# A change to a kernel

A Trainium2 kernel in Tile. Each change is traced through the code before it is run; then its result is given, and at the end why.

## The inputs

From the reference program:

~~~python
D_MODEL = 1024
BATCH = 1
SEQ = 1024
DEPTH = 1
GRID_W = 64
NA_WIDTH = D_MODEL // 2
NA_HEADS = 8
NA_HEAD_DIM = NA_WIDTH // NA_HEADS
WIN_ROWS_MAX = 8
WIN_COLS = 16
POOL_WIDTH = D_MODEL - NA_WIDTH
POOL_WINDOWS = (2, 4, 8, 16)
POOL_GROUPS = len(POOL_WINDOWS)
POOL_GROUP_DIM = POOL_WIDTH // POOL_GROUPS
MIX_WIDTH = NA_WIDTH + POOL_WIDTH
IN_WIDTH = 3 * NA_WIDTH + POOL_WIDTH
D_FF = -(-8 * D_MODEL // (3 * 256)) * 256
EPS = 1e-6
kernel_name = "hybrid_neighbourhood_attn_multiscale_pool_block"
_drawn_inputs = setup_inputs
def setup_inputs(seed: int = 0) -> dict:
    key = jax.random.key(seed)
    ks = jax.random.split(key, 14)
    f32 = jnp.float32
    nrm = lambda k, shape, fan_in: jax.random.normal(k, shape, f32) * fan_in ** -0.5
    gain = lambda k, shape: 1.0 + 0.02 * jax.random.normal(k, shape, f32)
    return {
        "x": jax.random.normal(ks[0], (BATCH, SEQ, D_MODEL), f32),
        "norm1_g": gain(ks[1], (DEPTH, D_MODEL)),
        "w_in": nrm(ks[2], (DEPTH, D_MODEL, IN_WIDTH), D_MODEL),
        "q_norm_g": gain(ks[3], (DEPTH, NA_HEAD_DIM)),
        "k_norm_g": gain(ks[4], (DEPTH, NA_HEAD_DIM)),
        "rpb": 0.1 * jax.random.normal(ks[5], (DEPTH, NA_HEADS, 2 * WIN_ROWS_MAX - 1, 2 * WIN_COLS - 1), f32),
        "w_pool": nrm(ks[6], (DEPTH, POOL_GROUPS, POOL_GROUP_DIM, POOL_GROUP_DIM), POOL_GROUP_DIM),
        "pool_scale": gain(ks[7], (DEPTH, POOL_WIDTH)),
        "w_out": nrm(ks[8], (DEPTH, MIX_WIDTH, D_MODEL), MIX_WIDTH),
        "norm2_g": gain(ks[9], (DEPTH, D_MODEL)),
        "w_gate": nrm(ks[10], (DEPTH, D_MODEL, D_FF), D_MODEL),
        "w_up": nrm(ks[11], (DEPTH, D_MODEL, D_FF), D_MODEL),
        "w_down": nrm(ks[12], (DEPTH, D_FF, D_MODEL), D_FF),
    }
def setup_inputs(seed=0):
    import zlib
    import numpy as np
    out = dict(_drawn_inputs(seed))
    spreads = {}
    factors = {'norm1_g': 4.401,
     'q_norm_g': 8.0,
     'k_norm_g': 8.0,
     'rpb': 17.868,
     'pool_scale': 4.978,
     'norm2_g': 12.57}
    for name, (base, spread) in spreads.items():
        noise = np.random.default_rng([zlib.crc32(name.encode()), seed]).standard_normal(out[name].shape)
        drawn = base * np.exp(spread * noise) if base else spread * noise
        out[name] = __import__('jax').numpy.asarray(drawn.astype(out[name].dtype))
    for name, factor in factors.items():
        out[name] = (out[name] * factor).astype(out[name].dtype)
    return out
~~~

## The kernel

This version passes the check below. Parts that the changes do not touch are left out, as marked.

~~~python
from contextlib import ExitStack
from functools import partial
import concourse.bass as bass
import concourse.tile as tile
from concourse import mybir
from concourse._compat import with_exitstack
from concourse.masks import make_identity
F32 = mybir.dt.float32
F32R = mybir.dt.float32r
AF = mybir.ActivationFunctionType
ALU = mybir.AluOpType
AX = mybir.AxisListType
PSUM = bass.MemoryType.PSUM
P = 128
DM = 1024
T = 1024
KC = DM // P
NT = T // P
NPAIR = 4
HD = 64
DFF = 2816
NFC = DFF // P
EPS = 1e-6
NEG = -1.0e30
BIG = 3.0e38
CG0 = [0, 1, 3, 4]
COLPAT = [0, 1, 1, 2]
RQ = [[0, 1], [0, 1, 2], [1, 2, 3], [2, 3]]
KE = 2
W0 = 42
KSS = 6
WARM = 17
CYC = [3, 3, 3, 4, 4, 4, 4, 4, 4, 4, 4, 5, 5, 5, 4, 4]
R0 = 22
FIRST = [3, 3, 4, 4, 4, 4, 4, 4, 4, 4, 4]
CYC3 = CYC
WCYC = [1] + [2] * 10 + [3]
POOL_W = [2, 4, 8, 16]
DGROUPS = [3, 4, 4]
NPF = NFC // 2
EARLY = 4
RING = 10
SLOTS = 45
LEADP = 3
@with_exitstack
def hybrid_block(ctx, tc, xT, xt, w1, wu, rpbx, wpool, wout, wgu, wd, g2, sm, out):
    nc = tc.nc
    cp = ctx.enter_context(tc.tile_pool(name="cp", bufs=1))
    dp = ctx.enter_context(tc.tile_pool(name="dp", bufs=1, space=bass.MemoryType.DRAM))
    yd = [dp.tile([P, T], F32, name=f"yd_{g}") for g in range(4)]
    sp = ctx.enter_context(tc.tile_pool(name="sp", bufs=SLOTS))
    tq_ = ExitStack()
    tq = tq_.enter_context(tc.tile_pool(name="tq", bufs=3))
    mmp = ctx.enter_context(tc.tile_pool(name="mmp", bufs=3, space=PSUM))
    stp = ctx.enter_context(tc.tile_pool(name="stp", bufs=4, space=PSUM))
    pop = ctx.enter_context(tc.tile_pool(name="pop", bufs=1, space=PSUM))
    def slot(dt, name, shape=None):
        return sp.tile(shape or [P, 1024], dt, tag="t4", name=name)
    def touch(a):
        nc.gpsimd.memset(a.bitcast(F32)[:, 0:1], 0.0)
    def bank(pool, name):
        return pool.tile([P, 512], F32, tag="b", name=name)
    sm_sb = cp.tile([P, 14], F32, name="sm_sb")
    g1_sb, psc_sb, gqk = sm_sb[:, 0:8], sm_sb[:, 8:12], sm_sb[:, 12:14]
    qscale = cp.tile([P, 1], F32, name="qscale")
    ident = cp.tile([P, P], F32, name="ident")
    make_identity(nc, ident)
    vx = cp.tile([P, NT], F32, name="vx")
    evx = cp.tile([P, NT], F32, name="evx")
    rstd = cp.tile([P, NT], F32, name="rstd")
    pin = pin_act = pin_dve = False
    def mm(*a, **k):
        i = nc.tensor.matmul(*a, **k)
        if pin:
            tc.keep_in_program_order(i)
    def tr(*a):
        i = nc.tensor.transpose(*a)
        if pin:
            tc.keep_in_program_order(i)
    def rsqrt(pool, y, v, n, nm):
        a = pool.tile([P, max(n, 16)], F32, name=f"rsq_{nm}", tag=f"rsq{n}")[:, :n]
        keep(nc.scalar.activation(a, v, AF.Ln))
        keep(nc.scalar.activation(y, a, AF.Exp, scale=-0.5))
        keepd(nc.vector.tensor_tensor(out=a, in0=y, in1=y, op=ALU.mult))
        keepd(nc.vector.scalar_tensor_tensor(out=a, in0=a, scalar=-0.5, in1=v, op0=ALU.mult, op1=ALU.mult))
        keepd(nc.vector.scalar_tensor_tensor(out=y, in0=a, scalar=1.5, in1=y, op0=ALU.add, op1=ALU.mult))
    def keep(i):
        if pin_act:
            tc.keep_in_program_order(i)
    def keepd(i):
        if pin_dve:
            tc.keep_in_program_order(i)
    def split(h, l, src):
        keep(nc.scalar.copy(h, src))
        keepd(nc.vector.tensor_tensor(out=l, in0=src, in1=h.bitcast(F32), op=ALU.subtract))
    raws = {}
    def fetch(key, src, shape, mk=None):
        name = "raw_" + "_".join(str(i) for i in key)
        raws[key] = mk(name) if mk else slot(F32, name, shape)
        nc.sync.dma_start(out=raws[key], in_=src)
    def cook(key, h, l):
        split(h, l, raws.pop(key))
    def mm3(ps, lh, ll, rh, rl, start, stop):
        mm(ps, lh, rh, start=start, stop=False)
        mm(ps, lh, rl, start=False, stop=False)
        mm(ps, ll, rh, start=False, stop=stop)
    xh, xl = [], []
    wp_h, wp_l = {}, {}
    def fetch_w1(p, kk):
        fetch(("w1", p, kk), w1[p, :, 2 * kk : 2 * kk + 2, :], [P, 2, 384])
    def fetch_first():
        w = slot(F32, "raw_w1_0_0", [P, 2, 384])
        x = slot(F32, "raw_x_0")
        raws["w1", 0, 0], raws["x", 0] = w, x
        nc.sync.dma_start(out=x[:, :512], in_=xT[0][:, :512])
        nc.sync.dma_start(out=w[:, 0], in_=w1[0, :, 0, :])
        nc.scalar.dma_start(out=sm_sb, in_=sm)
        nc.sync.dma_start(out=x[:, 512:], in_=xT[0][:, 512:])
        nc.sync.dma_start(out=w[:, 1], in_=w1[0, :, 1, :])
    def cook_w1_(p, kk):
# ... lines 121 to 125 left out
        if p == kk == 0:
            raw = raws.pop(("w1", 0, 0))
            yield
            split(hs[:, 0], ls[:, 0], raw[:, 0])
            yield
            split(hs[:, 1], ls[:, 1], raw[:, 1])
        else:
            cook(("w1", p, kk), hs, ls)
    def cook_w1(p, kk):
        for _ in cook_w1_(p, kk):
            pass
    def cook_x_(k):
        raw = raws.pop(("x", k))
        h = slot(F32R, f"xh_{k}")
        l = slot(F32R, f"xl_{k}")
        n = 512 if k == 0 else T
        for c in range(0, T, n):
            cs = slice(c, c + n)
            keep(nc.scalar.activation(h[:, cs], raw[:, cs], AF.Copy, scale=g1_sb[:, k : k + 1]))
            nc.vector.scalar_tensor_tensor(
                out=l[:, cs],
                in0=raw[:, cs],
                scalar=g1_sb[:, k : k + 1],
                in1=h[:, cs].bitcast(F32),
                op0=ALU.mult,
                op1=ALU.subtract,
            )
            yield
        xh.append(h)
        xl.append(l)
    def cook_x(k):
        for _ in cook_x_(k):
            pass
    kT, qT, vn, vs = {}, {}, {}, {}
    def proj_mm(p, t, ps, k):
        mm3(
            ps[:, :384],
            xh[k][:, t * P : t * P + P],
            xl[k][:, t * P : t * P + P],
            wp_h[p, k],
            wp_l[p, k],
            k == 0,
            k == KC - 1,
        )
    def proj_pass(p, t, ps, k, i):
        ts_ = slice(t * P, t * P + P)
        mm(
            ps[:, :384],
            (xl if i == 2 else xh)[k][:, ts_],
            (wp_l if i == 1 else wp_h)[p, k],
            start=k == 0 and i == 0,
            stop=k == KC - 1 and i == 2,
        )
    def proj_alloc(p):
        qh = slot(F32R, f"qh_{p}")
        ql = slot(F32R, f"ql_{p}")
        kh = slot(F32R, f"kh_{p}")
        kl = slot(F32R, f"kl_{p}")
        vnh = slot(F32R, f"vnh_{p}", [P, NT, P])
        vnl = slot(F32R, f"vnl_{p}", [P, NT, P])
        kT[p], qT[p], vn[p] = (kh, kl), (qh, ql), (vnh, vnl)
        for a in (qh, ql, kh, kl, vnh[:, 0], vnl[:, 0]):
            touch(a)
    qks = {}
    y8s = {}
    def proj_stats(p, tt, pss, mid=None):
        v8 = tq.tile([P, 8], F32, name=f"v8_{p}_{tt}", tag="v8")
        y8 = tq.tile([P, 8], F32, name=f"y8_{p}_{tt}", tag="y8")
        y8s[p, tt] = y8
        for i, ps in enumerate(pss):
            t = 2 * tt + i
            sq = tq.tile([P, 256], F32, name=f"sq_{p}_{t}", tag="sq", bufs=2)
            keep(nc.scalar.activation(sq, ps[:, :256], AF.Square))
            s4 = tq.tile([P, 4], F32, name=f"s4_{p}_{t}", tag="s4")
            keepd(
                nc.vector.tensor_reduce(
                    out=s4, in_=sq.rearrange("p (h d) -> p h d", d=HD), axis=AX.X, op=ALU.add
                )
            )
            keepd(
                nc.vector.tensor_scalar(
                    out=v8[:, 4 * i : 4 * i + 4],
                    in0=s4,
                    scalar1=1.0 / HD,
                    scalar2=evx[:, t : t + 1],
                    op0=ALU.mult,
                    op1=ALU.add,
                )
            )
        if mid:
            mid(p, 2 * tt, pss)
        rsqrt(tq, y8, v8, 8, f"q{p}_{tt}")
    def new_qn(p, t):
        return tq.tile([P, 256], F32, name=f"qn_{p}_{t}", tag="qn", bufs=5)
    def take(p, t, ps):
        qn = new_qn(p, t)
        nc.scalar.copy(qn, ps[:, :256])
        proj_vals(p, t, [ps])
        return qn
    def proj_norm(p, tt, pss):
        y8 = y8s.pop((p, tt))
        qk = []
        for i, ps in enumerate(pss):
            qn = new_qn(p, 2 * tt + i) if p == 0 else ps
            keepd(
                nc.vector.tensor_tensor(
                    out=qn.rearrange("p (h d) -> p h d", d=HD),
                    in0=ps[:, :256].rearrange("p (h d) -> p h d", d=HD),
                    in1=y8[:, 4 * i : 4 * i + 4].unsqueeze(2).to_broadcast([P, 4, HD]),
                    op=ALU.mult,
                )
            )
            qk.append(qn)
        qks[p, tt] = qk
    def proj_vals(p, t0, pss):
        vnh, vnl = vn[p]
        for t, ps in enumerate(pss, t0):
            keep(nc.scalar.activation(vnh[:, t, :], ps[:, 256:384], AF.Copy, scale=rstd[:, t : t + 1]))
            keepd(
                nc.vector.scalar_tensor_tensor(
                    out=vnl[:, t, :],
                    in0=ps[:, 256:384],
                    scalar=rstd[:, t : t + 1],
                    in1=vnh[:, t, :].bitcast(F32),
                    op0=ALU.mult,
                    op1=ALU.subtract,
                )
            )
    def proj_evac_a(p, tt, pss):
        proj_stats(p, tt, pss)
        proj_norm(p, tt, pss)
    def proj_evac_b(p, tt, pool=stp):
        (kh, kl), (qh, ql) = kT[p], qT[p]
        qk = qks.pop((p, tt))
        pt = bank(pool, f"qkt_{p}_{tt}")
        for s in range(2):
            for i in range(2):
                tr(
                    pt[:, s * 256 + i * P : s * 256 + i * P + P], qk[i][:, s * P : s * P + P], ident
                )
        c = slice(tt * 256, tt * 256 + 256)
        qo = [a.rearrange("p (h b q i) -> p h q b i", h=2, b=4, q=2)[:, tt // 2, tt % 2] for a in (qh, ql)]
        qi = pt[:, 0:256].rearrange("p (b i) -> p b i", b=4)
        keep(nc.scalar.activation(qo[0], qi, AF.Copy, scale=qscale))
        keepd(
            nc.vector.scalar_tensor_tensor(
                out=qo[1], in0=qi, scalar=qscale, in1=qo[0].bitcast(F32), op0=ALU.mult, op1=ALU.subtract
            )
        )
        split(kh[:, c], kl[:, c], pt[:, 256:512])
    def proj_shift(p):
        vs[p] = tuple(slot(F32R, f"vs{n}_{p}", [P, 2, 4, P]) for n in "hl")
        for nat, sh in zip(vn[p], vs[p]):
            n4 = nat.bitcast(F32).rearrange("p (r c) n -> p r c n", c=2)
            s4 = sh.bitcast(F32)
            nc.sync.dma_start(out=s4[0:96, 0], in_=n4[32:128, :, 0, :])
            nc.sync.dma_start(out=s4[96:128, 0], in_=n4[0:32, :, 1, :])
            nc.sync.dma_start(out=s4[0:32, 1], in_=n4[96:128, :, 0, :])
            nc.sync.dma_start(out=s4[32:128, 1], in_=n4[0:96, :, 1, :])
    mixf = {}
    wps = []
    def u_pool(up, hook):
        ones = up.tile([P, P], F32, name="ones", bufs=1)
        nc.gpsimd.memset(ones, 1.0)
        edge = up.tile([P, 4, 16], F32, name="edge", bufs=1)
        for g, w in enumerate(POOL_W):
            h = w // 2
            for t in range(h):
# ... lines 294 to 297 left out
        for half in range(2):
            ps = bank(stp, f"rb_{half}")
            dg = up.tile([P, 4, P], F32, name=f"dg_{half}", tag="dg", bufs=1)
            for i in range(4):
                t = 4 * half + i
                nc.vector.tensor_scalar(
                    out=dg[:, i], in0=ident, scalar1=rstd[:, t : t + 1], scalar2=None, op0=ALU.mult
                )
            mm(ps, ones, dg.rearrange("p i n -> p (i n)"), start=True, stop=True)
            nc.vector.tensor_copy(rb[:, half * 512 : half * 512 + 512], ps)
        us = {}
        def u_mm(g):
            wh, wl = wus[g]
            u = up.tile([P, T + 32], F32, name=f"u_{g}", tag="u")
            us[g] = u
            nc.gpsimd.memset(u[:, 0:16], 0.0)
            nc.gpsimd.memset(u[:, T + 16 : T + 32], 0.0)
            uv = u[:, 16 : 16 + T].rearrange("p (r k c e) -> p r c k e", r=4, k=4, c=8)
            rv = rb.rearrange("p (r c k e) -> p r c k e", r=4, c=8, k=4)
            for half in range(2):
                ps = bank(mmp, f"pu_{g}_{half}")
                hs = slice(half * 512, half * 512 + 512)
                for k in range(KC):
                    mm3(ps, wh[:, k], wl[:, k], xh[k][:, hs], xl[k][:, hs], k == 0, k == KC - 1)
                pv = ps.rearrange("p (r c k e) -> p r c k e", r=2, c=8, k=4)
                for i in range(2):
                    R = 2 * half + i
                    nc.vector.tensor_tensor(out=uv[:, R], in0=pv[:, i], in1=rv[:, R], op=ALU.mult)
                if g == half == 0:
                    hook()
        def u_win(g):
            u = us[g]
            w = POOL_W[g]
            hw = w // 2
            cur = u
            step = 1
            while step < w:
                nx = up.tile([P, T + 32], F32, name=f"pw_{g}_{step}", tag="pw")
                m = step // 2
                lo, hi = (1, T + 32) if step == 1 else (step, T + 32 - step)
                if step == 1:
                    a, c = cur[:, 0 : T + 31], cur[:, 1 : T + 32]
                else:
                    a, c = cur[:, lo - m : hi - m], cur[:, lo + m : hi + m]
                nc.vector.tensor_tensor(out=nx[:, lo:hi], in0=a, in1=c, op=ALU.add)
                cur = nx
                step *= 2
            o = 16
            nc.vector.tensor_tensor(
                out=cur[:, o : o + hw], in0=cur[:, o : o + hw], in1=edge[:, g, 0:hw], op=ALU.mult
            )
            if hw > 1:
                e0 = o + T - hw + 1
                nc.vector.tensor_tensor(
                    out=cur[:, e0 : e0 + hw - 1],
                    in0=cur[:, e0 : e0 + hw - 1],
                    in1=edge[:, g, 9 : 8 + hw],
                    op=ALU.mult,
                )
            d = slot(F32, f"d_{g}")
            dh = slot(F32R, f"dh_{g}")
            dl = slot(F32R, f"dl_{g}")
            nc.vector.scalar_tensor_tensor(
                out=d, in0=cur[:, o : o + T], scalar=1.0 / w, in1=u[:, o : o + T], op0=ALU.mult, op1=ALU.subtract
            )
            split(dh, dl, d)
            y = slot(F32, f"y_{g}")
            yv = y.rearrange("p (r c k e) -> p r k c e", r=4, c=8, k=4)
            wph, wpl = wps[0][:, g], wps[1][:, g]
            for half in range(2):
                ps = bank((stp, pop)[half], f"py_{g}_{half}")
                hs = slice(half * 512, half * 512 + 512)
                mm3(ps, wph, wpl, dh[:, hs], dl[:, hs], True, True)
                pv = ps.rearrange("p (r k c e) -> p r k c e", r=2, k=4, c=8)
                for i in range(2):
                    nc.scalar.activation(
                        yv[:, 2 * half + i], pv[:, i], AF.Copy, scale=psc_sb[:, g : g + 1]
                    )
            nc.sync.dma_start(out=yd[g], in_=y)
        for g in range(4):
# ... lines 378 to 380 left out
            if g < 3:
                cook_wu(g + 1)
            u_mm(g)
            if g:
                u_win(g - 1)
                cook_w1(1, g - 1)
        cook_w1(1, 3)
        return u_win
    wus = {}
    def fetch_wu(g):
        fetch(("wu", g), wu[g], [P, KC, P])
    def cook_wu(g):
        wus[g] = (slot(F32R, f"wuh_{g}", [P, KC, P]), slot(F32R, f"wul_{g}", [P, KC, P]))
        cook(("wu", g), *wus[g])
    su = ExitStack()
    up = su.enter_context(tc.tile_pool(name="up", bufs=2))
    fetch_first()
    warm = slot(F32R, "warm", [P, 256])
    nc.vector.memset(warm.bitcast(F32), 0.0)
    ps = bank(stp, "warm_ps")
    for _ in range(WARM):
        mm(ps[:, :256], warm[:, :P], warm, start=True, stop=True)
    for i in range(4):
# ... lines 404 to 406 left out
        fetch(("x", 2 * i + 1), xT[2 * i + 1], [P, T])
    for t in range(NT):
        fetch(("xt", t), xt[t], None)
    fetch_wu(0)
    fetch(("wp",), wpool, [P, 4, P])
    pin_act = True
    for i in range(4):
        if i:
            cook_w1(0, i)
            cook_x(2 * i)
        else:
            g = cook_w1_(0, 0)
            next(g)
            for _ in cook_x_(0):
                next(g, None)
        cook_x(2 * i + 1)
    ssx = cp.tile([P, NT], F32, name="ssx")
    for t in range(NT):
        raw = raws.pop(("xt", t))
        keep(nc.scalar.activation(raw, raw, AF.Square, accum_out=ssx[:, t : t + 1]))
    pin_act = False
    fetch_wu(1)
    proj_alloc(0)
    cook_wu(0)
    pj = [bank(pl, f"pj_0_{t}") for t, pl in enumerate((mmp, mmp, mmp, stp, stp, pop, stp, stp))]
    pin = True
    for k in range(KC):
        ts = range(8 if k < KE else 6)
        for h in ((0, 1, 2),) if k > 1 else ((0, 1), (2,)) if k else ((0,), (1,), (2,)):
            for t in ts:
                for i in h:
                    proj_pass(0, t, pj[t], k, i)
        if k == KSS:
            nc.vector.tensor_scalar(
                out=vx, in0=ssx, scalar1=1.0 / DM, scalar2=EPS, op0=ALU.mult, op1=ALU.add
            )
            nc.vector.tensor_scalar(out=evx, in0=vx, scalar1=EPS, scalar2=None, op0=ALU.mult)
            rsqrt(tq, rstd, vx, NT, "x")
            nc.vector.scalar_tensor_tensor(
                out=qscale, in0=gqk[:, 0:1], scalar=-(HD**-0.5), in1=gqk[:, 1:2], op0=ALU.mult, op1=ALU.mult
            )
    pin_act = pin_dve = True
    def pair(tt):
        pss = pj[2 * tt : 2 * tt + 2]
        proj_stats(0, tt, pss, proj_vals)
        proj_norm(0, tt, pss)
    def turn(tt):
        proj_evac_b(0, tt, (mmp, mmp, pop, stp)[tt])
    pair(0)
    pair(1)
    for k in range(KE, KC):
        proj_mm(0, 6, pj[6], k)
    turn(0)
    pair(2)
    for k in range(KE, KC):
        if k == 5:
            turn(1)
        proj_mm(0, 7, pj[7], k)
    turn(2)
    pair(3)
    pin = pin_act = pin_dve = False
    wp_hl = slot(F32R, "wp_hl", [P, 2, 4, P])
    wps += [wp_hl[:, 0], wp_hl[:, 1]]
    cook(("wp",), *wps)
    u_win = u_pool(up, lambda: turn(3))
    def attn_alloc(p):
        mf = slot(F32, f"mixf_{p}")
        mixf[p] = mf
        touch(mf)
        proj_shift(p)
    nbs = {}
    def load_bias(p, b):
        for H in range(2):
            if b == 2:
                nbs[p, 2, H] = nbs[p, 1, H]
                continue
            nb = ap.tile([P, 2, 384], F32, name=f"nb_{p}_{b}_{H}", tag="nb", bufs=4)
            nc.sync.dma_start(out=nb, in_=rpbx[p, COLPAT[b], :, H])
            nc.gpsimd.tensor_scalar(out=nb, in0=nb, scalar1=-1.0, scalar2=1.0, op0=ALU.mult, op1=ALU.mult)
            nbs[p, b, H] = nb
    blocks = [(p, b) for p in range(NPAIR) for b in range(4)]
    es = {}
    HH = [(H, j) for H in range(2) for j in range(2)]
    def scores(p, b):
        kv = [a.rearrange("p (r n) -> p r n", n=256) for a in kT[p]]
        qv = [a.rearrange("p (h b n) -> p h b n", h=2, b=4) for a in qT[p]]
        c0 = CG0[b] * 32
        pss = {(H, j): bank(stp, f"s_{p}_{b}_{H}_{j}") for H, j in HH}
        for H in range(2):
            for n, (x, y) in enumerate(((0, 0), (0, 1), (1, 0))):
                for j in range(2):
                    js = slice(64 * j, 64 * j + 64)
                    mm(
                        pss[H, j][:, :384],
                        qv[x][js, H, b],
                        kv[y][js, H : H + 3, c0 : c0 + P],
# ... lines 503 to 506 left out
        for H in range(2):
            sm = tp.tile([P, 2], F32, name=f"sm_{p}_{b}_{H}", tag="sm")
            r = tp.tile([P, 2], F32, name=f"r_{p}_{b}_{H}", tag="r")
            for j in range(2):
                e[H, j] = tp.tile([P, 384], F32, name=f"e_{p}_{b}_{H}_{j}", tag="e", bufs=8)
                m = tp.tile([P, 1], F32, name=f"m_{p}_{b}_{H}_{j}", tag="m", bufs=4)
                nc.vector.tensor_tensor_reduce(
                    out=e[H, j],
                    in0=pss[H, j][:, :384],
                    in1=nbs[p, b, H][:, j],
                    scale=1.0,
                    scalar=BIG,
                    op0=ALU.add,
                    op1=ALU.min,
                    accum_out=m,
                )
                nc.scalar.activation(
                    e[H, j], e[H, j], AF.Exp, bias=m, scale=-1.0, accum_out=sm[:, j : j + 1]
                )
            nc.vector.reciprocal(r, sm)
            for j in range(2):
                a = e[H, j]
                def norm(out, in0, s1):
                    nc.gpsimd.tensor_scalar(
                        out=out, in0=in0, scalar1=s1, scalar2=1.0, op0=ALU.mult, op1=ALU.mult
                    )
                rj = r[:, j : j + 1]
                if H == 0:
                    norm(a, a, rj)
                else:
                    norm(e[0, j][0:64, 256:384], a[0:64, 0:128], rj[0:64])
                    norm(a[:, 128:384], a[:, 128:384], rj)
    def transposes(p, b):
        e = es.pop((p, b))
        pts = [bank(stp, f"pt_{p}_{b}_{j}") for j in range(3)]
        for j in range(2):
            for i in range(5):
                src = e[0, j][:, i * P : i * P + P] if i < 3 else e[1, j][:, (i - 2) * P : (i - 1) * P]
                tr(pts[2][:, j * P : j * P + P] if i == 4 else pts[j][:, i * P : i * P + P], src, ident)
        for j in range(2):
            split(pthl[0][:, j, 0:512], pthl[1][:, j, 0:512], pts[j])
        split(
            pthl[0][:, :, 512:640], pthl[1][:, :, 512:640], pts[2][:, :256].rearrange("p (j i) -> p j i", j=2)
        )
    def values(p, b):
        po = bank(pop, f"po_{p}_{b}")
        pv = po.rearrange("p (j n) -> p j n", j=2)
        for R in range(4):
            base = [0, 2, 5, 8][R] * 64
            q0, nq = RQ[R][0] * 64, len(RQ[R]) * 64
            dst = pv[:, :, q0 : q0 + nq]
            if b == 0 or b == 3:
                vh, vl = (a[:, 2 * R + (b == 3), :] for a in vn[p])
            else:
                vh, vl = (a[:, b - 1, R, :] for a in vs[p])
            ph, pl = (a[:, :, base : base + nq] for a in pthl)
            mm(dst, vh, ph, start=R == 0, stop=False, skip_group_check=True)
            mm(dst, vh, pl, start=False, stop=False, skip_group_check=True)
            mm(dst, vl, ph, start=False, stop=R == 3, skip_group_check=True)
        mv = mixf[p].rearrange("p (q b i) -> p q b i", q=4, b=4)
        for j in range(2):
            pr = slice(64 * j, 64 * j + 64)
            nc.scalar.copy(mv[pr, :, b, :], pv[pr, j].rearrange("p (q i) -> p q i", q=4))
    def step(v, more):
        if v < len(blocks):
            if v % 4 == 0:
                attn_alloc(v // 4)
            scores(*blocks[v])
            if v + 1 < len(blocks):
                load_bias(*blocks[v + 1])
        if 1 < v <= len(blocks):
            values(*blocks[v - 2])
        more(4 * v)
        more(4 * v + 1)
        if 0 < v <= len(blocks):
            transposes(*blocks[v - 1])
        more(4 * v + 2)
        more(4 * v + 3)
    late = []
    def flush():
        while late:
            proj_evac_b(late.pop(), 3)
    def g_proj(p):
        proj_alloc(p)
        last = p + 1 == NPAIR
        qns = {}
        def finish(t, ps):
            qns[t] = take(p, t, ps)
            if t % 2:
                proj_evac_a(p, t // 2, [qns.pop(t - 1), qns.pop(t)])
                if t > 1:
                    proj_evac_b(p, t // 2 - 1)
        def together(ts, hook):
            pss = [bank(mmp, f"pj_{p}_{t}") for t in ts]
            for kk in range(4):
                for t, ps in zip(ts, pss):
                    for k in (2 * kk, 2 * kk + 1):
                        proj_mm(p, t, ps, k)
                        yield
                hook(kk)
            for t, ps in zip(ts, pss):
                finish(t, ps)
        yield from together((0, 1), lambda kk: flush() if kk == 2 else None)
        for t in range(2, NT - 3 * last):
            ps = bank(mmp, f"pj_{p}_{t}")
            for k in range(KC):
                proj_mm(p, t, ps, k)
                yield
            finish(t, ps)
            if last:
                if t == 2:
                    for g in range(4):
                        mixf[4 + g] = slot(F32, f"yr_{g}")
                        nc.sync.dma_start(out=mixf[4 + g], in_=yd[g])
            else:
                if t == 5:
                    fetch_w1(p + 1, 0)
                if t == 6:
                    cook_w1(p + 1, 0)
        if last:
            yield from together((5, 6, 7), first_wo)
        late.append(p)
        if p + 1 < NPAIR:
            for i in range(1, 4):
                fetch_w1(p + 1, i)
                cook_w1(p + 1, i)
    mix = {}
    def alloc_mix(cs, hfs=(0, 1)):
        if len(cs) == 2:
            for hf in hfs:
                for nm in range(2):
                    s_ = slot(F32R, f"mx_{cs[0]}_{hf}_{nm}", [P, 2, 512])
                    for i, c in enumerate(cs):
                        mix[c, hf, nm] = s_[:, i]
        else:
            for nm in range(2):
                s_ = slot(F32R, f"mx_{cs[0]}_{nm}")
                for hf in range(2):
                    mix[cs[0], hf, nm] = s_[:, 512 * hf : 512 * hf + 512]
    def split_mix(c, hf, eh=nc.scalar, el=nc.gpsimd):
        src = mixf[c][:, 512 * hf : 512 * hf + 512]
        h, l = mix[c, hf, 0], mix[c, hf, 1]
        if eh is nc.scalar:
            eh.copy(h, src)
        else:
            eh.tensor_copy(h, src)
        el.tensor_tensor(out=l, in0=src, in1=h.bitcast(F32), op=ALU.subtract)
    def first_mix(cs):
        alloc_mix(cs, (0,))
        split_mix(cs[0], 0, nc.gpsimd, nc.vector)
        split_mix(cs[1], 0, nc.scalar, nc.vector)
    def first_wo(kk):
        if kk == 0:
            fetch_wo(2, 0)
# ... lines 661 to 672 left out
    def fetch_wo(c2, nh):
        fetch(("wo", c2, nh), wout[c2, nh], [P, 2, 512])
    def cook_wo(c2, nh):
        ts_ = [slot(F32R, f"wo_{c2}_{nh}_{nm}", [P, 2, 512]) for nm in range(2)]
        raw = raws.pop(("wo", c2, nh))
        for i in range(2):
            split(ts_[0][:, i], ts_[1][:, i], raw[:, i])
        for i in range(2):
            for nm in range(2):
                wo[2 * c2 + i, nh, nm] = ts_[nm][:, i]
    def w_out(t, nh, cs, n):
        ps = bank(stp if n else mmp, f"pw_{t}_{nh}_{n}")
        ns = slice(nh * 512, nh * 512 + 512)
        ts_ = slice(t % 4 * P, t % 4 * P + P)
        hf = t // 4
        for i, c in enumerate(cs):
            mm3(
                ps,
# ... lines 691 to 696 left out
            )
            yield
        nc.vector.tensor_tensor(out=x2[t][:, ns], in0=ps, in1=x2[t][:, ns], op=ALU.add)
    six = (4, 5, 6, 7, 0, 1)
    eight = six + (2, 3)
    x2 = []
    def g_dense():
        for p in range(1, 4):
            yield from g_proj(p)
        for cs in ((4, 5), (6, 7), (0, 1)):
            alloc_mix(cs, (1,))
        x2.extend(slot(F32, f"x2_{t}") for t in range(4))
        for t in range(4):
            nc.sync.dma_start(out=x2[t], in_=xt[t])
        yield "wo"
        for c2 in (2, 3):
            fetch_wo(c2, 1)
        gs = [w_out(t, 0, six, 0) for t in range(3)]
        for i in range(len(six)):
            for g in gs:
                next(g)
                yield
        for g in gs:
            next(g, None)
        yield from w_out(3, 0, six, 0)
        cook_wo(2, 1)
        fetch_wo(0, 1)
# ... lines 724 to 728 left out
        for t in range(4):
            for i, _ in enumerate(w_out(t, 1, six, 0)):
                if i % 3 == 2 and t < 3:
                    split_mix(six[2 * t + i // 3], 1, nc.scalar, (nc.gpsimd, nc.vector)[i // 3])
                yield
            x2.append(slot(F32, f"x2_{4 + t}"))
            nc.sync.dma_start(out=x2[4 + t], in_=xt[4 + t])
            if t == 1:
# ... lines 737 to 742 left out
        for t in (4, 5):
            gs[t - 4] = w_out(t, 0, eight, 0)
            for _ in six:
                next(gs[t - 4])
                yield
        tail.extend(gs[:2])
    tail = []
    def run(n):
        for _ in range(n):
            if next(dense, "end") in ("wo", "end"):
                return True
        return False
    dense = g_dense()
    pin = True
    run(R0)
    u_win(3)
    su.close()
    sa = ExitStack()
    ap = sa.enter_context(tc.tile_pool(name="ap", bufs=1))
    tp = sa.enter_context(tc.tile_pool(name="tp", bufs=3))
    pthl = [ap.tile([P, 2, 640], F32R, name=f"pt_{h}") for h in "hl"]
    load_bias(0, 0)
    def more(u):
        if u < 11:
            run(FIRST[u])
        elif u < 43:
            run((CYC if u < 27 else CYC3)[(u - 11) % 16])
        elif u == 43:
            run(1000)
        elif u > W0:
            run(WCYC[min(u - W0 - 1, len(WCYC) - 1)])
    for v in range(len(blocks) + 1):
        if v % 4 == 3:
            flush()
        step(v, more)
    run(1000)
    values(*blocks[-1])
    pin = False
    sa.close()
    alloc_mix((3,))
    for hf in range(2):
        split_mix(3, hf)
    for t in range(4):
        for nh in range(2):
            for _ in w_out(t, nh, (2, 3), 1):
                pass
    for g in tail:
        for _ in g:
            pass
    tq_.close()
    sm2 = ctx.enter_context(tc.tile_pool(name="sm2", bufs=3))
    rg = ctx.enter_context(tc.tile_pool(name="rg", bufs=RING))
    x2d = [dp.tile([P, DM], F32, name=f"x2d_{t}") for t in range(NT)]
    gsd = [dp.tile([7, P, 512], F32, name=f"gsd_{f}") for f in range(NPF)]
    g2b = slot(F32, "g2b")
    nc.sync.dma_start(out=g2b, in_=g2.to_broadcast([P, DM]))
    junk = slot(F32, "junk")
    banks2 = (mmp, mmp, pop)
    nbk = 0
    ACTO = {}
    h2 = {}
    def act_op(o):
        ACTO[o] = [
            [slot(F32R, f"b{o}_{q}_{nm}", [P, 2, 512]) for nm in "hl"] for q in range(2)
        ]
    def turn_op(o, tt, srcs):
        nonlocal nbk
        ts_ = slice(tt % 2 * 256, tt % 2 * 256 + 256)
        for q in range(2):
            pt = bank(banks2[nbk % 3], f"ht_{o}_{tt}_{q}")
            nbk += 1
            for s in range(2):
                for i in range(2):
                    k = 2 * q + s
                    tr(
                        pt[:, s * 256 + i * P : s * 256 + i * P + P], srcs[i][:, k * P : k * P + P], ident
                    )
            hi, lo = ACTO[o][q]
            split(hi[:, :, ts_], lo[:, :, ts_], pt.rearrange("p (s n) -> p s n", s=2))
    def norm2(tt):
        v = sm2.tile([P, 16], F32, name=f"v2_{tt}", tag="v2")[:, :2]
        y = sm2.tile([P, 16], F32, name=f"y2_{tt}", tag="y2")[:, :2]
        for i in range(2):
            t = 2 * tt + i
            ss = sm2.tile([P, 16], F32, name=f"s2_{t}", tag="s2")[:, :1]
            nc.scalar.dma_start(out=x2d[t], in_=x2[t])
            nc.scalar.activation(junk, x2[t], AF.Square, accum_out=ss)
            nc.vector.tensor_scalar(
                out=v[:, i : i + 1], in0=ss, scalar1=1.0 / DM, scalar2=EPS, op0=ALU.mult, op1=ALU.add
            )
        rsqrt(sm2, y, v, 2, f"h{tt}")
        for i in range(2):
            t = 2 * tt + i
            h2[t] = x2[t]
            nc.vector.scalar_tensor_tensor(
                out=h2[t], in0=x2[t], scalar=y[:, i : i + 1], in1=g2b, op0=ALU.mult, op1=ALU.mult
            )
        if tt < 2:
# ... lines 841 to 845 left out
        for i in range(2):
            t = 2 * tt + i
            a, b_ = h2.pop(t - 4), h2.pop(t)
            a0, a1, b0, b1 = a[:, :512], a[:, 512:], b_[:, :512], b_[:, 512:]
            nc.vector.tensor_tensor(out=a0, in0=b0, in1=a0, op=ALU.subtract)
            nc.vector.tensor_tensor(out=t2[:, i], in0=b1, in1=a0, op=ALU.subtract)
            nc.gpsimd.tensor_tensor(out=b0, in0=b1, in1=b0, op=ALU.subtract)
            nc.gpsimd.tensor_tensor(out=a1, in0=a1, in1=t2[:, i], op=ALU.subtract)
            lows.append((a0, a1))
            highs.append((b0, b1))
        src = {
            "t2": [t2[:, 0], t2[:, 1]],
            "t3": [h[0] for h in highs],
# ... lines 859 to 861 left out
        }
        for o in src:
            turn_op(o, tt - 2, src[o])
    MF = [(m, f) for f in range(NPF) for m in range(2)]
    raww, sums, wop = {}, {}, {}
    def fetch_w(i):
        m, f = MF[i]
        raww[i] = []
        for j in range(2):
            r = slot(F32, f"raw_{'gu'[m]}_{f}_{j}", [P, 2, 512])
            nc.sync.dma_start(out=r, in_=wgu[m, f, j])
            raww[i].append(r)
        (r0, r1) = raww[i]
        sums[i] = {"11": r0[:, 0], "12": r1[:, 0], "22": r1[:, 1], "s3": r0[:, 1], "s4": r1[:, 0]}
    def sum_w(i):
        m, f = MF[i]
        r0, r1 = raww[i]
        sa = slot(F32, f"sa_{m}_{f}", [P, 2, 512])
        s1, s2 = sa[:, 0], sa[:, 1]
        tt = nc.gpsimd.tensor_tensor
        tt(out=s1, in0=r0[:, 1], in1=r1[:, 1], op=ALU.add)
        tt(out=s2, in0=s1, in1=r0[:, 0], op=ALU.subtract)
        tt(out=r0[:, 1], in0=r0[:, 0], in1=r0[:, 1], op=ALU.subtract)
        sums[i]["s1"], sums[i]["s2"] = s1, s2
    def cook_w(i, o):
        w = slot(F32R, f"w_{i}_{o}", [P, 2, 512])
        wop[i, o] = w
        if o == "s4":
            x = sums[i]["12"]
            nc.gpsimd.tensor_tensor(out=x, in0=x, in1=sums[i]["s2"], op=ALU.subtract)
        split(w[:, 0], w[:, 1], sums[i][o])
    def product(i, ps, wo_, bo, chain, parts=range(4)):
        w = wop.pop((i, wo_))
        for k in range(4):
            h, l = ACTO[bo][k // 2]
            sl = slice(k * P, k * P + P)
            ops = ((w[:, 0, sl], h[:, k % 2]), (w[:, 0, sl], l[:, k % 2]), (w[:, 1, sl], h[:, k % 2]))
            for n, (x, y) in enumerate(ops):
                mm(
                    ps,
# ... lines 902 to 908 left out
    def new_res(i):
        m, f = MF[i]
        res[i] = [
            rg.tile([P, 2, 512], F32, tag="w", name=f"{'gu'[m]}r_{f}_{c}") for c in range(2)
        ]
    def add(out, ps, b_):
        nc.vector.tensor_tensor(out=out, in0=ps, in1=b_, op=ALU.add)
    def settle(i, c, l, src):
        if i % 2 == 0:
            nc.scalar.activation(res[i][c][:, l], src, AF.Silu)
        else:
            g = res[i - 1][c][:, l]
            eng = nc.vector if c == l == 0 else nc.gpsimd
            eng.tensor_tensor(out=res[i][c][:, l], in0=src, in1=g, op=ALU.mult)
    def first(i, ps):
        new_res(i)
        product(i, ps, "11", "11", False)
        nc.scalar.copy(res[i][0][:, 1], ps)
    def second(i, ps):
        product(i, ps, "12", "21", True)
        settle(i, 0, 0, ps)
    def rest(i, y, z, w, after, mid=None):
        a, b_ = res[i]
        u2, u3 = a[:, 1], b_[:, 1]
        ps = bank(y, f"y_{i}")
# ... lines 934 to 960 left out
        tt = nc.gpsimd.tensor_tensor
        tt(out=sa[:, 0], in0=a[:, 1], in1=b_[:, 1], op=ALU.add)
        tt(out=sa[:, 1], in0=sa[:, 0], in1=a[:, 0], op=ALU.subtract)
        tt(out=sb[:, 0], in0=a[:, 0], in1=a[:, 1], op=ALU.subtract)
        tt(out=sb[:, 1], in0=b_[:, 0], in1=sa[:, 1], op=ALU.subtract)
# ... lines 966 to 1002 left out
    LATE = ("s2", "s3", "s1", "22", "s4")
# ... lines 1004 to 1010 left out
        for _ in range(3):
# ... lines 1012 to 1014 left out
        def after(o):
            cook_w(nxt, o)
            if nxt == EARLY and o == "s2":
                cook_w(nxt, "11")
            if nxt == EARLY and o == "s1":
                cook_w(nxt, "12")
# ... lines 1021 to 1028 left out
        def after(o):
            if i + 1 < len(MF):
                cook_w(i + 1, o)
        x, *yzw = sets[i % 2]
        ps = bank(x, f"x_{i}")
# ... lines 1034 to 1040 left out
    def quad(c, i, l):
        return x2[c + 4 * i][:, 512 * l : 512 * l + 512]
    ORDER = ((0, "11"), (1, "21"), (4, "t2"), (5, "t3"), (2, "t4"), (3, "t1"), (6, "22"))
    SUMS = {"t2": (("t1", "12", "11"), ("t2", "22", "t1")), "t3": (("t3", "22", "12"), ("t4", "21", "t2"))}
# ... lines 1045 to 1050 left out
    def quads(g, *qs):
        for q in qs:
            r, cc = int(q[0]) - 1, int(q[1]) - 1
            wq[g][q] = []
            for p0, n in halves[g]:
                w = slot(F32, f"raw_d_{q}_{p0}", [P, 2, 512])[:, :n]
                nc.sync.dma_start(out=w, in_=wd[r, cc, :, p0 : p0 + n])
                wq[g][q].append(w)
        if "12" in qs:
            wq[g]["t2"] = [slot(F32, f"dt2_{p0}", [P, 2, 512])[:, :n] for p0, n in halves[g]]
            wq[g]["t1"], wq[g]["t3"], wq[g]["t4"] = (wq[g][q] for q in ("11", "12", "21"))
    rawa = {}
    def load_a(g, o):
        rawa[g, o] = []
        for p0, n in halves[g]:
            r = slot(F32, f"raw_a{o}_{p0}", [P, 2, 512])[:, :n]
            for y in range(n):
                nc.sync.dma_start(out=r[:, y], in_=gsd[p0 + y][o])
            rawa[g, o].append(r)
    def split_a(g, o, x):
        p0, n = halves[g][x]
        a = [slot(F32R, f"a{o}_{p0}_{nm}", [P, 2, 512])[:, :n] for nm in "hl"]
        split(*a, rawa[g, o][x])
        opnd[g, o, x] = a
    def split_b(g, o, bo, x):
        p0, n = halves[g][x]
        b_ = []
        for nm in "hl":
            if nm == "h" or g == 0:
                t = rg.tile([P, 2, 512], F32R, tag="w", name=f"db{bo}_{p0}_{nm}")
            else:
                t = slot(F32R, f"db{bo}_{p0}_{nm}", [P, 2, 512])
            b_.append(t[:, :n])
        split(*b_, wq[g][bo][x])
        opnd[g, bo, x] = b_
    def block_sum(g, o, a, b_, x):
        w = wq[g]
        keepd(nc.vector.tensor_tensor(out=w[o][x], in0=w[a][x], in1=w[b_][x], op=ALU.subtract))
# ... lines 1089 to 1110 left out
    def upto(n):
        nonlocal done
        while done < min(n, len(stream)):
            for f in stream[done][0]:
                f()
            stream[done][1]()
            done += 1
    def down(g, ps, c, o, bo, chain, n0=0, n1=512):
# ... lines 1119 to 1132 left out
    def ship(c, i, l, n0=0, n1=512):
        t = c + 4 * i
        ns = slice(512 * l + n0, 512 * l + n1)
        nc.sync.dma_start(out=out[t][:, ns], in_=x2[t][:, ns])
    def dadd(out, ps, b_):
        keepd(nc.vector.tensor_tensor(out=out, in0=ps, in1=b_, op=ALU.add))
    A, B = sets
    PLAN = ((A, False), (A, True), (B, False), (A, False), (A, True), (B, False), (B, True))
    DEST = (None, (0, 0), None, (1, 1), (1, 0), (1, 1), (0, 1))
# ... lines 1142 to 1152 left out
        last = g == len(DGROUPS) - 1
# ... lines 1154 to 1182 left out
def _tau(a):
    return a.reshape(4, 4, 8, 8, -1).transpose(0, 2, 1, 3, 4).reshape(T, -1)
# ... lines 1185 to 1188 left out
    half, cg, rq, c8 = p // 64, p // 32 % 2, p // 8 % 4, p % 8
# ... lines 1190 to 1206 left out
):
# ... lines 1208 to 1217 left out
    small += [np.tile(np.asarray(g)[0], 2)[None] for g in (q_norm_g, k_norm_g)]
# ... lines 1219 to 1232 left out
    args = [
        nc.dram_tensor(f"in_{n}", a.shape, mybir.dt.from_np(a.dtype), kind="ExternalInput").ap()
        for n, a in arrays.items()
    ]
    out = nc.dram_tensor("out_x", (NT, P, DM), F32, kind="ExternalOutput").ap()
# ... lines 1238 to 1246 left out
~~~

## The check

Each version is built for the chip and then run in the instruction-level simulator with its race detector on. The run must end, and the outputs must be finite and agree with the reference within bounds. A version can fail by a data race, a semaphore race, a deadlock, NaN or inf, wrong values, a read of memory that it has not written, or a refusal by the build. The simulator fills memory that was never written with NaN and refuses most reads of bytes that still belong to an earlier tile. Tile gives a tile its slot at its first write; tiles of one tag take their slots in the order in which the code first writes them, while other ready work may be reordered; a deadlock over slots is found when the kernel is built.

## Change 1, to the kernel above

~~~diff
--- before.py
+++ after.py
@@ -28,13 +28,12 @@
 RQ = [[0, 1], [0, 1, 2], [1, 2, 3], [2, 3]]
 KE = 2
 W0 = 42
-KSS = 6
 WARM = 17
 CYC = [3, 3, 3, 4, 4, 4, 4, 4, 4, 4, 4, 5, 5, 5, 4, 4]
 R0 = 22
 FIRST = [3, 3, 4, 4, 4, 4, 4, 4, 4, 4, 4]
 CYC3 = CYC
-WCYC = [1] + [2] * 10 + [3]
+WCYC = [1, 4, 4, 1, 1] + [2] * 6 + [3]
 POOL_W = [2, 4, 8, 16]
 DGROUPS = [3, 4, 4]
 NPF = NFC // 2
@@ -188,20 +187,24 @@
             touch(a)
     qks = {}
     y8s = {}
-    def proj_stats(p, tt, pss, mid=None):
-        v8 = tq.tile([P, 8], F32, name=f"v8_{p}_{tt}", tag="v8")
-        y8 = tq.tile([P, 8], F32, name=f"y8_{p}_{tt}", tag="y8")
-        y8s[p, tt] = y8
-        for i, ps in enumerate(pss):
+    v8s = {}
+    def stats_a(p, tt, srcs):
+        v8s[p, tt] = []
+        for i, src in enumerate(srcs):
             t = 2 * tt + i
             sq = tq.tile([P, 256], F32, name=f"sq_{p}_{t}", tag="sq", bufs=2)
-            keep(nc.scalar.activation(sq, ps[:, :256], AF.Square))
+            keep(nc.scalar.activation(sq, src[:, :256], AF.Square))
             s4 = tq.tile([P, 4], F32, name=f"s4_{p}_{t}", tag="s4")
             keepd(
                 nc.vector.tensor_reduce(
                     out=s4, in_=sq.rearrange("p (h d) -> p h d", d=HD), axis=AX.X, op=ALU.add
                 )
             )
+            v8s[p, tt].append(s4)
+    def stats_b(p, tt):
+        v8 = tq.tile([P, 8], F32, name=f"v8_{p}_{tt}", tag="v8")
+        for i, s4 in enumerate(v8s[p, tt]):
+            t = 2 * tt + i
             keepd(
                 nc.vector.tensor_scalar(
                     out=v8[:, 4 * i : 4 * i + 4],
@@ -212,9 +215,11 @@
                     op1=ALU.add,
                 )
             )
-        if mid:
-            mid(p, 2 * tt, pss)
-        rsqrt(tq, y8, v8, 8, f"q{p}_{tt}")
+        v8s[p, tt] = v8
+    def stats_c(p, tt):
+        y8 = tq.tile([P, 8], F32, name=f"y8_{p}_{tt}", tag="y8")
+        y8s[p, tt] = y8
+        rsqrt(tq, y8, v8s.pop((p, tt)), 8, f"q{p}_{tt}")
     def new_qn(p, t):
         return tq.tile([P, 256], F32, name=f"qn_{p}_{t}", tag="qn", bufs=5)
     def take(p, t, ps):
@@ -252,9 +257,11 @@
                 )
             )
     def proj_evac_a(p, tt, pss):
-        proj_stats(p, tt, pss)
+        stats_a(p, tt, pss)
+        stats_b(p, tt)
+        stats_c(p, tt)
         proj_norm(p, tt, pss)
-    def proj_evac_b(p, tt, pool=stp):
+    def proj_evac_b(p, tt, pool=mmp):
         (kh, kl), (qh, ql) = kT[p], qT[p]
         qk = qks.pop((p, tt))
         pt = bank(pool, f"qkt_{p}_{tt}")
@@ -323,8 +330,8 @@
                 for i in range(2):
                     R = 2 * half + i
                     nc.vector.tensor_tensor(out=uv[:, R], in0=pv[:, i], in1=rv[:, R], op=ALU.mult)
-                if g == half == 0:
-                    hook()
+                if 2 * g + half < 3:
+                    hook(2 * g + half + 1)
         def u_win(g):
             u = us[g]
             w = POOL_W[g]
@@ -423,11 +430,16 @@
     ssx = cp.tile([P, NT], F32, name="ssx")
     for t in range(NT):
         raw = raws.pop(("xt", t))
-        keep(nc.scalar.activation(raw, raw, AF.Square, accum_out=ssx[:, t : t + 1]))
+        acc = ssx[:, t : t + 1]
+        if t % 2:
+            nc.vector.tensor_tensor_reduce(
+                out=raw, in0=raw, in1=raw, scale=1.0, scalar=0.0, op0=ALU.mult, op1=ALU.add, accum_out=acc
+            )
+        else:
+            keep(nc.scalar.activation(raw, raw, AF.Square, accum_out=acc))
     pin_act = False
     fetch_wu(1)
     proj_alloc(0)
-    cook_wu(0)
     pj = [bank(pl, f"pj_0_{t}") for t, pl in enumerate((mmp, mmp, mmp, stp, stp, pop, stp, stp))]
     pin = True
     for k in range(KC):
@@ -436,39 +448,43 @@
             for t in ts:
                 for i in h:
                     proj_pass(0, t, pj[t], k, i)
-        if k == KSS:
-            nc.vector.tensor_scalar(
-                out=vx, in0=ssx, scalar1=1.0 / DM, scalar2=EPS, op0=ALU.mult, op1=ALU.add
-            )
-            nc.vector.tensor_scalar(out=evx, in0=vx, scalar1=EPS, scalar2=None, op0=ALU.mult)
-            rsqrt(tq, rstd, vx, NT, "x")
-            nc.vector.scalar_tensor_tensor(
-                out=qscale, in0=gqk[:, 0:1], scalar=-(HD**-0.5), in1=gqk[:, 1:2], op0=ALU.mult, op1=ALU.mult
-            )
+    for t in (6, 7):
+        for k in range(KE, KC):
+            proj_mm(0, t, pj[t], k)
     pin_act = pin_dve = True
+    stats_a(0, 0, pj[:2])
+    keepd(nc.vector.tensor_scalar(out=vx, in0=ssx, scalar1=1.0 / DM, scalar2=EPS, op0=ALU.mult, op1=ALU.add))
+    keepd(nc.vector.tensor_scalar(out=evx, in0=vx, scalar1=EPS, scalar2=None, op0=ALU.mult))
+    stats_b(0, 0)
+    rsqrt(tq, rstd, vx, NT, "x")
+    stats_c(0, 0)
+    proj_norm(0, 0, pj[:2])
+    cook_wu(0)
+    keepd(
+        nc.vector.scalar_tensor_tensor(
+            out=qscale, in0=gqk[:, 0:1], scalar=-(HD**-0.5), in1=gqk[:, 1:2], op0=ALU.mult, op1=ALU.mult
+        )
+    )
+    proj_vals(0, 0, pj[:2])
     def pair(tt):
         pss = pj[2 * tt : 2 * tt + 2]
-        proj_stats(0, tt, pss, proj_vals)
+        stats_a(0, tt, pss)
+        stats_b(0, tt)
+        proj_vals(0, 2 * tt, pss)
+        stats_c(0, tt)
         proj_norm(0, tt, pss)
-    def turn(tt):
-        proj_evac_b(0, tt, (mmp, mmp, pop, stp)[tt])
-    pair(0)
+    proj_evac_b(0, 0)
     pair(1)
-    for k in range(KE, KC):
-        proj_mm(0, 6, pj[6], k)
-    turn(0)
     pair(2)
-    for k in range(KE, KC):
-        if k == 5:
-            turn(1)
-        proj_mm(0, 7, pj[7], k)
-    turn(2)
-    pair(3)
     pin = pin_act = pin_dve = False
     wp_hl = slot(F32R, "wp_hl", [P, 2, 4, P])
     wps += [wp_hl[:, 0], wp_hl[:, 1]]
     cook(("wp",), *wps)
-    u_win = u_pool(up, lambda: turn(3))
+    def hook(tt):
+        proj_evac_b(0, tt)
+        if tt == 1:
+            pair(3)
+    u_win = u_pool(up, hook)
     def attn_alloc(p):
         mf = slot(F32, f"mixf_{p}")
         mixf[p] = mf
@@ -578,6 +594,8 @@
             values(*blocks[v - 2])
         more(4 * v)
         more(4 * v + 1)
+        if v % 4 == 3:
+            flush()
         if 0 < v <= len(blocks):
             transposes(*blocks[v - 1])
         more(4 * v + 2)
@@ -585,7 +603,7 @@
     late = []
     def flush():
         while late:
-            proj_evac_b(late.pop(), 3)
+            proj_evac_b(late.pop(), 3, stp)
     def g_proj(p):
         proj_alloc(p)
         last = p + 1 == NPAIR
@@ -607,7 +625,7 @@
             for t, ps in zip(ts, pss):
                 finish(t, ps)
         yield from together((0, 1), lambda kk: flush() if kk == 2 else None)
-        for t in range(2, NT - 3 * last):
+        for t in range(2, NT - 2 * last):
             ps = bank(mmp, f"pj_{p}_{t}")
             for k in range(KC):
                 proj_mm(p, t, ps, k)
@@ -624,7 +642,7 @@
                 if t == 6:
                     cook_w1(p + 1, 0)
         if last:
-            yield from together((5, 6, 7), first_wo)
+            yield from together((6, 7), first_wo)
         late.append(p)
         if p + 1 < NPAIR:
             for i in range(1, 4):
@@ -772,8 +790,6 @@
         elif u > W0:
             run(WCYC[min(u - W0 - 1, len(WCYC) - 1)])
     for v in range(len(blocks) + 1):
-        if v % 4 == 3:
-            flush()
         step(v, more)
     run(1000)
     values(*blocks[-1])
~~~

### Trace

1. Diff, in order.
 - Constants: `KSS` removed; `WCYC` becomes `[1, 4, 4, 1, 1] + [2] * 6 + [3]`.
 - `proj_stats` is split into `stats_a` (tags sq, s4), `stats_b` (v8) and `stats_c` (y8, rsq8), with a new dict `v8s`.
 - `proj_evac_b` defaults to pool mmp instead of stp.
 - `u_mm` calls `hook` after three halves.
 - Odd `ssx` columns move to `nc.vector.tensor_tensor_reduce`.
 - `cook_wu(0)`, the vx/evx/rstd/qscale block and the projections of t = 6, 7 move; `turn` goes; `hook` also runs `pair(3)`.
 - `flush` moves inside `step` and uses stp.
 - The last `g_proj` takes t = 2..5 singly and (6, 7) together.

2. `stats_a/b/c`. `stats_a` appends two s4 tiles to `v8s[p, tt]`; `stats_b` enumerates that list before replacing it by v8; `stats_c` pops v8. Tag s4 has 3 slots (pool tq). Pair 0 takes two, pair 1 the third, and its second waits for pair 0's first, freed by `stats_b(0, 0)`, which stands earlier in the pinned Vector order. In p > 0 the three run back to back in `proj_evac_a`. y8 is popped by `proj_norm`, after `stats_c` in every caller. Names and lifetimes agree.

3. `tensor_tensor_reduce` with out, in0 and in1 all `raw`. Is the scalar a start value? The attention code passes `scalar=BIG` with `op1=ALU.min`, so it is; 0.0 with add gives the sum of squares. Both inputs are the same SBUF fp32 tile, so start quadrants agree, and `raw` is not read afterwards, having been popped. `acc` for t = 1, 3, 5, 7 is a separate 4-byte column of `ssx`; the even ones stay on Scalar. All eight columns are written before `vx` reads `ssx`, a dependency Tile records.

4. Order of the first statistics. `stats_a(0, 0)` does not touch `evx`; `vx`, `evx` come next, then `stats_b` reads `evx`. `rsqrt(tq, rstd, vx, NT, "x")` precedes `proj_vals`, which reads `rstd`. `qscale` precedes `proj_evac_b(0, 0)`. Can the pinned lists deadlock? Each pinned Scalar or Vector entry needs only projections for t = 0, 1, already ahead on PE, or fetched tiles. No entry needs a later one.

5. Projections. The k loop does eight tiles for k = 0, 1 and six for k = 2..7; then t = 6 does k = 2..7, then t = 7. `start` comes at k = 0 and `stop` at k = 7, each group in its own bank, in pinned order. Groups do not share banks, so no `first_mm` clears another's bits, a hazard the Trainium skill's PSUM page describes.

6. PSUM slots at start. stp order: warm_ps, pj3, pj4, pj6, pj7 (the last on warm's bank), rb_0, rb_1. rb_0 needs pj3 freed, done by `pair(1)`; rb_1 needs pj4, done by `pair(2)`; both stand before `u_pool`. pj6 and pj7 stay until `pair(3)` in `hook(1)`, before any `py_0_0`, since `u_win(0)` runs after `u_mm(1)`. pj5 in pop is freed by `pair(2)`. mmp order: pj0, pj1, pj2, qkt_0_0, pu_0_0, qkt_0_1, pu_0_1, qkt_0_2, pu_1_0, qkt_0_3. qkt_0_0 waits for pj0, last read by `proj_vals(0, 0, pj[:2])`, written earlier. Each later one waits only on evacuations earlier in the code.

7. Tag qn, 5 slots. Pair 0: qn0, qn1; `proj_evac_b(0, 0)` reads both; pair 1: qn2, qn3; pair 2: qn4, then qn5 on qn0's slot. `pair(3)`: qn6 on qn1's slot, qn7 on qn2's, whose transposes are in `proj_evac_b(0, 1)`, executed just before within `hook(1)`. Had `pair(3)` come first, qn7 would wait on a later instruction; `proj_evac_b(0, tt)` precedes `if tt == 1`. `hook(2)` reads qks of pair 2, `hook(3)` those of pair 3: both exist.

8. t4 order. Old: raw wu_1, six from `proj_alloc(0)` (touched), wuh_0, wul_0, wp_hl. New: the same sequence, as nothing between takes t4. `wus[0]` is filled before `u_mm(0)`. Some lines of `u_pool` are left out and are not guessed at.

9. mmp in `g_proj`. After t = 3: pj_2, pj_3, qkt_0, then pj_4. `take` copies and `proj_vals` frees each pj; qkt is freed by the splits. For the last p, `together((6, 7))` holds two of three banks; at `finish(7)`, `proj_evac_b(3, 2)` takes a third or a freed one. t = 5 is now odd inside the loop: evac_a(2), evac_b(1). All pairs 0..2 are turned, and pair 3 goes to `late`.

10. Yield counts. `g_proj(3)` still gives 16 + 32 + 16 = 64 (before, 16 + 24 + 24). CYC adds to 64. `first_wo(0)` moves from the 47th `next` (u = 39) to the 53rd (u = 40); kk = 3 stays at u = 43. These lie before `attn_alloc(3)` at u = 48, so t4 order is kept. The body of `first_wo` is partly left out; a later point cannot precede a write of mixf that it followed before.

11. `flush`. `late` gets 1 at u = 11, 2 at u = 27, 3 at u = 43, i.e. v = 2, 6, 10. The flush is in v = 3, 7, 11, before `scores(p, 0)` at v = 4, 8, 12. In v = 3, u = 12 and 13 bring the next projection to 9 yields, short of the 13th `next` where kk = 2 flushes, so the step's flush empties `late`. Its stp bank must come from `scores(v)`, which holds four. Those are freed by `tensor_tensor_reduce`, needing e slots: 8, with four held by block v-1 and the other four freed by `transposes` in step v-1. So no wait returns to PE work queued behind the flush. At v = 11 `w_out` may hold three mmp banks, but the flush passes `stp`.

12. `WCYC`. Cumulative `next` calls after "wo": old 2, 4, 6, 8 for u = 44..47, new 4, 8, 9, 10; from there a lead of two. The first 18 do the three-way loop, 24 close w_out(3), so the 25th falls at u = 54 (old 55) and the 37th at u = 58 (old 59). Could a hidden line there read `mixf[2]` too early? `values(2, 3)` is block 11, issued at v = 13 before u = 52, so it precedes both. `mixf[1]` is finished at v = 9. The t4 requests from the 25th call on still follow `attn_alloc(3)`.

13. Removed names: printed users of `KSS`, `turn` and `proj_stats` are all replaced. No new operand is illegal for its engine.

14. Forecast: a pass. The riskiest new access is qn7 in `pair(3)` together with the PSUM reuse around `hook`; `proj_evac_b(0, tt)` standing before `pair(3)` closes it. What remains open is the left-out text of `first_wo`, `g_dense` and `u_pool`.

Verdict before the run: it passes the check (chance of passing: 88 in 100).

### Result

The version passed the check. It also gave the right result on a Trainium2 chip.

## Why change 1 passed

A near version deadlocked:

~~~text
DeadlockException: Deadlock detected!
Tile nb_3_3_0_3537 (needed by I-3538, InstDMACopy from kernel.py::500) is waiting for a slot of tag 'nb' of pool 'ap' (bufs=4); all of that tag's slots are held by nb_3_0_0_3147, nb_3_0_1_3150, nb_3_1_0_3289, nb_3_1_1_3292.
Tile qkt_3_3_3199 (needed by I-3200, InstMatmult from kernel.py::76) is waiting for a slot of tag 'b' of pool 'mmp' (bufs=3); all of that tag's slots are held by pw_0_0_0_3172, pw_1_0_0_3176, pw_2_0_0_3180.
[cut]
~~~

From that version to this one:

~~~diff
--- before.py
+++ after.py
@@ -604,5 +604,5 @@
     def flush():
         while late:
-            proj_evac_b(late.pop(), 3)
+            proj_evac_b(late.pop(), 3, stp)
     def g_proj(p):
         proj_alloc(p)
~~~

The easiest place to break was the flush for p = 3. It now stands in `step`, after `more(4 * v + 1)`. At v = 11, `more(44)` and `more(45)` make 4 + 4 calls after "wo". By then the three `w_out` generators hold every mmp bank, each with two or three of its six chunks issued. A bank is freed only after the closing `tensor_tensor` into `x2`, which needs all six. `mm` and `tr` are pinned there, so the remaining chunks stand on TensorE behind the flush's transposes.

The near version lacked only `stp` in `proj_evac_b(late.pop(), 3, stp)`, so the new default `pool=mmp` applied. Its message shows `qkt_3_3_3199` waiting for mmp while `pw_0_0_0_3172`, `pw_1_0_0_3176` and `pw_2_0_0_3180` hold all three banks. The `nb_3_3_0_3537` wait is likely downstream: block (3, 0)'s scores, which would free `nb_3_0_0_3147`, come later on TensorE.

With `stp`, the bank comes from block 11's scores, whose `tensor_tensor_reduce` reads depend on nothing behind the flush. The passing kernel was protected twice: its default was `stp`, and it flushed before `step(11)`, before any `w_out` call.

The deciding rule comes from the message and the code: a pinned instruction cannot wait for a slot that is freed only after later pinned work on the same engine.

The trace in hindsight. Step 11 decided it: it set the three mmp banks of `w_out` against the flush at v = 11 and closed the doubt with `stp`. Its "may hold" is in fact certain, as eight calls have been made and three open all the groups.

Step 4 is false in "Each pinned Scalar or Vector entry needs only projections for t = 0, 1": `pair(1)` and `pair(2)` are pinned too and need t = 2 to 5, and `proj_evac_b(0, 0)` needs its transposes. All of these stand earlier on TensorE, so its conclusion holds.

Steps 8, 10 and 12 left open the omitted lines of `u_pool`, `first_wo` and `g_dense`; the pass settles these for the simulator, and the chip run gave the right result.

To carry over. When a default PSUM pool changes and a pinned call moves to a later point, check at that point which unfinished accumulation groups hold the pool's banks and whether the work that frees them is pinned behind the call.
